# A change to a kernel

A Trainium2 kernel in raw Bass. Each change is traced through the code before it is run; then its result is given, and at the end why.

## The inputs

From the reference program:

~~~python
D_MODEL = 1024
BATCH = 1
SEQ = 512
DEPTH = 1
N_HEADS = 16
HEAD_DIM = 64
N_KV = 4
HPG = N_HEADS // N_KV
ATTN_DIM = N_HEADS * HEAD_DIM
KV_DIM = N_KV * HEAD_DIM
CMP_BLOCK = 32
CMP_STRIDE = 16
CMP_HIDDEN = 256
SEL_BLOCK = 64
N_SEL = 16
WINDOW = 512
Q_BLOCK = 128
FORCE_BONUS = 1e4
LRU_WIDTH = 1024
LRU_BLOCKS = 16
LRU_BW = LRU_WIDTH // LRU_BLOCKS
CONV_W = 4
LRU_C = 8.0
D_FF = -(-8 * D_MODEL // 768) * 256
IN_DIM = ATTN_DIM + 6 * KV_DIM + 3 * N_HEADS + 2 * LRU_WIDTH + 2 * D_MODEL
EPS = 1e-6
DEPTH_2 = 2
GRID_W = 64
ROPE_THETA = 10000.0
NEG_INF = -1e30
N_GROUPS = 4
GROUP_WIDTH = D_MODEL // N_GROUPS
MIX_WIDTH = N_GROUPS * GROUP_WIDTH
D_FF_2 = 256 * ((8 * D_MODEL // 3 + 255) // 256)
NA_HEAD_DIM = 64
NA_HEADS = GROUP_WIDTH // NA_HEAD_DIM
NA_KH = 8
NA_KW = 16
MLA_HEADS = 4
MLA_V = GROUP_WIDTH // MLA_HEADS
MLA_NOPE = 64
MLA_ROPE = 32
MLA_Q_RANK = D_MODEL // 4
MLA_KV_RANK = D_MODEL // 8
DIFF_HEADS = 4
DIFF_V = GROUP_WIDTH // DIFF_HEADS
def setup_inputs(seed=0):
    out = dict(first_inputs(seed))
    for name, value in second_inputs(seed + 1).items():
        if name != "x":
            out[name + "_2"] = value
    return out
def setup_inputs(seed=0):
    import zlib
    import numpy as np
    out = dict(_drawn_inputs(seed))
    spreads = {}
    factors = {'norm1_g': 4.44,
     'q_norm_g': 8.0,
     'k_norm_g': 8.0,
     'cmp_pos_k': 8.0,
     'cmp_b1_k': 8.0,
     'cmp_b2_k': 8.0,
     'cmp_b1_v': 6.263,
     'cmp_b2_v': 3.48,
     'lru_ba': 8.0,
     'lru_bi': 8.0,
     'norm2_g': 3.509,
     'na_q_norm_2': 4.889,
     'na_k_norm_2': 4.862,
     'mla_q_lat_norm_2': 4.467,
     'mla_q_norm_2': 5.121,
     'mla_k_norm_2': 4.423,
     'diff_q_norm_2': 5.297,
     'diff_k_norm_2': 7.058,
     'diff_subln_2': 2.979,
     'gqa_q_norm_2': 6.218,
     'gqa_k_norm_2': 5.61,
     'ffn2_norm_2': 2.892,
     't5_bias_2': 3.555,
     'na_rpb_2': 4.652}
    for name, (base, spread) in spreads.items():
        noise = np.random.default_rng([zlib.crc32(name.encode()), seed]).standard_normal(out[name].shape)
        drawn = base * np.exp(spread * noise) if base else spread * noise
        out[name] = __import__('jax').numpy.asarray(drawn.astype(out[name].dtype))
    for name, factor in factors.items():
        out[name] = (out[name] * factor).astype(out[name].dtype)
    return out
~~~

## The kernel

This version passes the check below. Parts that the changes do not touch are left out, as marked.

~~~python
from contextlib import ExitStack
import math
import numpy as np
import concourse.bass as bass
from concourse import mybir
F32 = mybir.dt.float32
F32R = mybir.dt.float32r
ACT = mybir.ActivationFunctionType
ALU = mybir.AluOpType
AX = mybir.AxisListType
P = 128
T = 512
TB = T // P
D = 1024
# ... lines 15 to 21 left out
NH, NG, HPG, HD = 16, 4, 4, 64
ATT = NH * HD
KV = NG * HD
# ... lines 25 to 35 left out
GRID = 64
ROWS = T // GRID
GW = 256
# ... lines 39 to 42 left out
MQ, MKV, MN, MR = 256, 128, 64, 32
MD = MN + MR
BUCKETS, MAXDIST = 32, 128
# ... lines 46 to 48 left out
        self.sem, self.total, self.base = sem, 0, 0
    def up(self, times=1, by=1):
        self.total += times * by
        return self.sem, by
    def at(self, n):
        return self.sem, n + self.base
    def all(self):
        return self.sem, self.total
# ... lines 57 to 59 left out
    rows, at = {}, [0, 0]
# ... lines 61 to 101 left out
        back = np.zeros((heads, len(chunks), P), f)
# ... lines 103 to 110 left out
    into, back = np.zeros((P, 8, 8), f), np.zeros((8, 8, P), f)
# ... lines 112 to 126 left out
    for o, cb in enumerate((0, 1, 3)):
# ... lines 128 to 148 left out
    row, col = angles(tok // GRID, 32), angles(tok % GRID, 32)
# ... lines 150 to 283 left out
        last = mm(out, whi, lo(kc), start=False, stop=stop and kc == kcs - 1)
# ... lines 285 to 287 left out
        s.base = s.total
# ... lines 289 to 294 left out
    def _(pe):
        pe.drain().then_inc(k.pe_finished.sem, 1)
        for other in ("scalar", "vector", "gpsimd"):
            pe.wait_ge(done[other], n)
    @k.block.scalar
    def _(act):
        act.drain().then_inc(k.act_finished.sem, 1)
        for other in ("tensor", "vector", "gpsimd"):
            act.wait_ge(done[other], n)
    @k.block.vector
    def _(dve):
        dve.drain().then_inc(k.dve_finished.sem, 1)
        for other in ("tensor", "scalar", "gpsimd"):
            dve.wait_ge(done[other], n)
    @k.block.gpsimd
    def _(pool):
        pool.drain().then_inc(k.pool_finished.sem, 1)
        for other in ("tensor", "scalar", "vector"):
            pool.wait_ge(done[other], n)
# ... lines 314 to 368 left out
        at = 0
# ... lines 370 to 381 left out
def ffn(k, scale, gain):
    nc = k.nc
    handover(k)
    with ExitStack() as mem:
        def sb(name, shape, dt=F32):
            return mem.enter_context(nc.sbuf_tensor(k.name(name), shape, dt))
        uhi, ulo = sb("uhi", [P, FC, T], F32R), sb("ulo", [P, FC, T], F32R)
        gate, up, th = sb("gate", [P, 2, T]), sb("up", [P, 2, T]), sb("th", [P, 2, T])
        n0, c0, loops = k.unit, k.chunk, FC // 2
        bank = [k.bank[(c0 + u) % 4] for u in range(4)]
        @k.block.tensor
        def _(pe):
            pe.wait_ge(*k.h_lo.all())
            with pe.Fori(0, loops) as i:
                for u in range(4):
                    pe.wait_ge(k.lo_split.sem, i * 4 + (n0 + u + 1))
                    pe.wait_ge(k.acc_read.sem, i * 4 + (c0 + u - 3))
                    products(k, bank[u][:, :], (n0 + u) % RING, KC, P, 0, lambda c: k.hhi[:, c, :],
                             lambda c: k.hlo[:, c, :]).then_inc(k.units_done.sem, 1)
# ... lines 401 to 446 left out
def project(k, chunks, into, heads):
# ... lines 448 to 451 left out
    bank = lambda c: k.bank[(c0 + c) % 4]
# ... lines 453 to 483 left out
    def _(act):
        for c in range(n + 1):
            act_splits(k, act, n0 + min(c, n - 1) + AHEAD)
            if c < n:
# ... lines 488 to 495 left out
                if "dup" in ch:
# ... lines 497 to 499 left out
                    nc.scalar.copy(hi[64:P, 0:T - 1], ch["dest"][64:P, 1:T]).then_inc(*k.dup_hi.up())
# ... lines 501 to 508 left out
    def _(dve):
        dve.wait_ge(*k.rinv_ready.all())
# ... lines 511 to 518 left out
        for c in range(n + 1):
            dve_splits(k, dve, n0 + min(c, n - 1) + AHEAD)
            if c < n:
                rows = chunks[c]["rows"]
                if c in dups and dups.index(c) >= 2:
                    dve.wait_ge(*k.dup_lo.at(dups.index(c) - 1))
                if c in turned and turned.index(c) >= 2:
                    dve.wait_ge(k.tiles_turned.sem, int(turn_end[turned.index(c) - 1]))
# ... lines 527 to 539 left out
        for e, src in enumerate(chunk["turn"][b:b + 4]):
# ... lines 541 to 544 left out
def copy_tiles(k, act, chunk):
    for b in range(0, len(chunk["turn"]), 4):
        j = k.copies
        k.copies += 1
        width = chunk["turn_rows"][1] - chunk["turn_rows"][0]
# ... lines 550 to 553 left out
def head_scales(k, rn, heads):
# ... lines 555 to 557 left out
    def _(act):
        act.wait_ge(*used)
        nc.scalar.activation(rn[0:heads, :], k.bank[4][0:heads, :], ACT.Sqrt, bias=k.eps[0:heads, 0:1])\
            .then_inc(*k.std_ready.up())
    ready = k.std_ready.all()
    @k.block.vector
    def _(dve):
        dve.wait_ge(*ready)
        nc.vector.reciprocal(rn[0:heads, :], rn[0:heads, :]).then_inc(*k.rn_ready.up())
def normalize(k, items, back, rn, heads, tmp=None):
# ... lines 568 to 573 left out
    def _(pe):
        pe.wait_ge(*k.rn_ready.all())
        def spread(i):
            if i >= 2:
                pe.wait_ge(*k.xn_done.at(i - 1))
            it = items[i]
            nc.tensor.matmul(k.bank[5 - i % 2][0:it["rows"], :], back[0:heads, it["norm"], 0:it["rows"]],
                             rn[0:heads, :], start=True, stop=True).then_inc(*k.spread_done.up())
# ... lines 582 to 593 left out
    def _(act):
        for i in range(n):
            it = items[i]
            if "reorder" in it:
                act.wait_ge(*k.xn_done.at(i + 1))
                nc.scalar.copy(it["reorder"][0], it["reorder"][1]).then_inc(*k.reordered.up())
            if "split" in it:
                act.wait_ge(*k.xn_done.at(i + 1))
                nc.scalar.copy(it["split"][0], it["out"]).then_inc(*k.lat_hi.up())
    @k.block.vector
    def _(dve):
        for i in range(n):
# ... lines 606 to 609 left out
            if i in ropes:
                r = ropes.index(i)
# ... lines 612 to 614 left out
            nc.vector.scalar_tensor_tensor(out=out, in0=it["src"], scalar=it["gain"],
# ... lines 616 to 627 left out
                    .then_inc(*k.rope_out.up())
                dve.wait_ge(*k.rope_out.at(r + 1))
            if "split" in it:
                s = splits.index(i)
# ... lines 632 to 679 stand in the diff
        for t in range(n + 1):
            while todo and t < n and todo[0][0] - 8 <= t:
                first, former, out, src, factor = todo.pop(0)
                if former >= 0:
# ... lines 684 to 736 stand in the diff
        act.wait_ge(*z_ready(use))
        nc.scalar.activation(zz(use), z(use), ACT.Square).then_inc(*act_ready.up())
    def on_act_tanh(act, use):
        act.wait_ge(*dve_ready.at(2 * use + 2))
        nc.scalar.activation(zz(use), zz(use), ACT.Tanh, scale=math.sqrt(2.0 / math.pi)).then_inc(*act_ready.up())
# ... lines 742 to 746 left out
    def on_dve_end(dve, use, link):
        dve.wait_ge(*act_ready.at(2 * use + 2))
        nc.vector.tensor_scalar(zz(use), zz(use), 0.5, 0.5, ALU.mult, ALU.add).then_inc(*link.up())
        dve.wait_ge(*link.all())
# ... lines 751 to 757 left out
        def _(sp):
            for b in range(TB):
                sp.dma_start(xtok[:, b, :], x[0, b * P:(b + 1) * P, :]).then_inc(k.x_landed, 16)
# ... lines 761 to 772 left out
        def _(dve):
            for t in range(2):
                dve.wait_ge(*k.vec_turned.at(t + 1))
                nc.vector.tensor_copy(k.vec[:, t, :], k.bank[6 + t][:, 0:P]).then_inc(*k.vec_ready.up())
            for e in range(2):
                dve.wait_ge(*k.t5_done.at(e + 1))
                nc.vector.tensor_scalar(k.t5row[0:4, e * T:(e + 1) * T], k.bank[4 + e][0:4, :], -1.0, None, ALU.mult)\
                    .then_inc(*k.t5_ready.up())
        @k.block.gpsimd
        def _(pool):
            pool.wait_ge(*k.t5_ready.at(2))
            pool.dma_start(k.t5_dram, k.t5row[0:4, :]).then_inc(k.tables_out, 16)
# ... lines 785 to 799 left out
        def _(pool):
            pool.wait_ge(k.tables_out, 32)
        handover(k)
def vector(k, name, row=0):
    t, at = k.rows[name]
    return k.vec[:, t, at + row:P]
def first_block(k, w):
    nc = k.nc
    with ExitStack() as block_mem:
        def sb(name, shape, dt=F32, mem=block_mem, side=None):
            return mem.enter_context(nc.sbuf_tensor(k.name(name), shape, dt, side=side))
        with ExitStack() as att_mem:
            def asb(name, shape, dt=F32):
                return sb(name, shape, dt, att_mem)
            qT, kT = asb("qT", [P, KC, T]), asb("kT", [P, 4, T])
            vals = [asb(f"vals{b}", [P, TB, KV]) for b in range(2)]
            gates = asb("gates", [P, TB, 3 * NH])
            kcmp, vcmp = asb("kcmp", [P, NG, 32]), asb("vcmp", [P, NG, HPG * HD])
            otok = asb("otok", [P, TB, ATT])
# ... lines 819 to 839 left out
def first_projection(k, mem, qT, kT, vals, gates, dhi, dlo):
    nc = k.nc
    sb = lambda name, shape: mem.enter_context(nc.sbuf_tensor(k.name(name), shape, F32))
    into, back = sb("into1", [P, 12, NORM1_HEADS]), sb("back1", [NORM1_HEADS, 12, P])
    rn, tmp, gain = sb("rn1", [NORM1_HEADS, T]), sb("proj", [P, 2, T]), sb("qgain", [P, 1])
    @k.block.gpsimd
    def _(pool):
        for tile, name in ((into, "into1"), (back, "back1")):
            pool.dma_start(tile[:, :, :], k.consts[name]).then_inc(*k.stage_landed.up(by=16))
    k.stage_ready = k.stage_landed.all()
    chunks = [dict(rows=P, dest=tmp[:, (4 * b + g) % 2, :], dup=(dhi[b][:, g, :], dlo[b][:, g, :]))
              for b in range(2) for g in range(NG)]
    chunks += [dict(rows=P, dest=qT[:, c, :], norm=c) for c in range(KC)]
    chunks += [dict(rows=P, dest=kT[:, c, :], norm=KC + c) for c in range(4)]
    for b in range(2):
        for c in range(2):
            chunks.append(dict(rows=P, dest=tmp[:, c, :], turn_rows=(0, P),
                               turn=[tmp[:, c, i * P:(i + 1) * P] for i in range(TB)],
                               tiles=vals[b][:, :, c * P:(c + 1) * P]))
    chunks.append(dict(rows=3 * NH, dest=tmp[0:3 * NH, 0, :], turn_rows=(0, 3 * NH),
                       turn=[tmp[0:3 * NH, 0, i * P:(i + 1) * P] for i in range(TB)], tiles=gates[:, :, :]))
# ... lines 861 to 863 left out
    def _(dve):
        nc.vector.tensor_scalar(gain[:, :], vector(k, "q_norm_g")[:, 0:1], -HD ** -0.5, None, ALU.mult)\
            .then_inc(*k.small_ready.up())
        dve.wait_ge(*k.small_ready.all())
    items = [dict(norm=c, rows=P, src=qT[:, c, :], out=qT[:, c, :], gain=gain[:, 0:1]) for c in range(KC)]
    items += [dict(norm=KC + c, rows=P, src=kT[:, c, :], out=kT[:, c, :],
                   gain=vector(k, "k_norm_g", 1 + c // 2)[:, 0:1]) for c in range(4)]
    normalize(k, items, back, rn, NORM1_HEADS)
def causal_attention(k, mem, qT, kT, vals, gates, otok):
    nc = k.nc
    sb = lambda name, shape: mem.enter_context(nc.sbuf_tensor(k.name(name), shape, F32))
    dist, bias = sb("dist", [P, T]), sb("bias", [P, 2, T])
    @k.block.gpsimd
    def _(pool):
# ... lines 878 to 898 stand in the diff
    @k.block.tensor
    def _(pe):
        for c in range(KC):
            if c >= 4:
                pe.wait_ge(*k.side_lo.at(c - 3))
            for b in range(TB):
                last = nc.tensor.transpose(k.bank[c % 4][:, b * P:(b + 1) * P], tok[:, b, c * P:(c + 1) * P],
                                           k.ident[:, :])
            last.then_inc(*k.side_turned.up())
    @k.block.scalar
    def _(act):
        for c in range(KC):
            act.wait_ge(*k.side_turned.at(c + 1))
            nc.scalar.copy(hi[:, c, :], k.bank[c % 4][:, :]).then_inc(*k.side_hi.up())
    @k.block.vector
    def _(dve):
        for c in range(KC):
            dve.wait_ge(*k.side_hi.at(c + 1))
            nc.vector.tensor_tensor(lo[:, c, :], k.bank[c % 4][:, :], hi[:, c, :].bitcast(F32), ALU.subtract)\
                .then_inc(*k.side_lo.up())
def spread(ap, n, at=None):
    dims = [list(d) for d in ap.ap]
    dims.insert(len(dims) if at is None else at, [0, n])
    return bass.AP(ap.tensor, ap.offset, dims)
def compress(k, w, mem, dhi, dlo, kcmp, vcmp, gates):
    nc = k.nc
    sb = lambda name, shape, dt=F32: mem.enter_context(nc.sbuf_tensor(k.name(name), shape, dt))
# ... lines 926 to 932 left out
    bias, kraw, ksq, kroot = sb("cbias", [P, 4]), sb("kraw", [P, cols]), sb("ksq", [P, cols]), sb("kroot", [P, cols])
# ... lines 934 to 937 left out
    def _(pool):
        w2 = w["cmp_w2_k"][0].rearrange("(c p) d -> p c d", p=P)
        for h in range(2):
            pool.dma_start(w2k[:, :, h * HD:(h + 1) * HD], w2).then_inc(*k.stage_landed.up(by=16))
        pool.dma_start(w2v[:, :, :], w["cmp_w2_v"][0].rearrange("(c p) d -> p c d", p=P))\
            .then_inc(*k.stage_landed.up(by=16))
        pool.dma_start(b2v[:, :], w["cmp_b2_v"]).then_inc(*k.stage_landed.up(by=16))
# ... lines 945 to 948 left out
    def _(pe):
        pe.wait_ge(*k.pos_lo.at(2))
        for b in range(2):
            if b == 1:
                pe.wait_ge(*k.z_ready.at(1))
# ... lines 954 to 977 left out
        pe.wait_ge(*k.rep_ready.at(1))
# ... lines 979 to 986 left out
    def _(act):
        for b in range(2):
            for e in range(2):
                last = nc.scalar.copy(phi[b][:, :, e], pos[b][:, 0:16])
            last.then_inc(*k.pos_hi.up())
        act_splits(k, act, n0 + 3 + AHEAD)
        nc.scalar.activation(gates[:, :, :], gates[:, :, :], ACT.Tanh, scale=0.5).then_inc(*k.gate_tanh.up())
# ... lines 994 to 1001 left out
        act.wait_ge(*k.rep_zero.at(1))
# ... lines 1003 to 1006 left out
        last.then_inc(*k.rep_ready.up())
# ... lines 1008 to 1011 left out
    def _(dve):
        for b in range(2):
            dve.wait_ge(*k.pos_hi.at(b + 1))
# ... lines 1015 to 1017 left out
            last.then_inc(*k.pos_lo.up())
        nc.vector.memset(rep[:, :, :, :, :], 0.0).then_inc(*k.rep_zero.up())
        nc.vector.memset(kcmp[:, :, :], 0.0).then_inc(*k.cmp_zero.up())
        nc.vector.memset(vcmp[:, :, :], 0.0).then_inc(*k.cmp_zero.up())
        dve_splits(k, dve, n0 + 3 + AHEAD)
        dve.wait_ge(*k.gate_tanh.at(1))
# ... lines 1024 to 1056 left out
    sb = lambda name, shape: mem.enter_context(nc.sbuf_tensor(k.name(name), shape, F32))
    bias, mask = sb("cmpbias", [P, TB, NH * 32]), sb("cmpmask", [P, TB, 32])
    s, pT = sb("cs", [P, 2, NH * 32]), sb("cpT", [P, 2, NH * 32])
    low, tot = sb("clow", [P, 2, NH]), sb("ctot", [P, 2, NH])
    @k.block.gpsimd
    def _(pool):
        pool.dma_start(bias[:, :, :], k.consts["cmpbias"]).then_inc(*k.stage_landed.up(by=16))
        pool.dma_start(mask[:, :, :], k.consts["cmpmask"]).then_inc(*k.stage_landed.up(by=16))
# ... lines 1065 to 1139 left out
        sb = lambda name, shape, dt=F32: mem.enter_context(nc.sbuf_tensor(k.name(name), shape, dt))
# ... lines 1141 to 1145 left out
        lam, cw, cb = vector(k, "lru_lambda"), vector(k, "conv_w"), vector(k, "conv_b")
        n0, c0 = k.unit, k.chunk
        bank = lambda c, e: k.bank[(c0 + 2 * c + e) % 4]
# ... lines 1149 to 1287 left out
        sb = lambda name, shape, dt=F32: mem.enter_context(nc.sbuf_tensor(k.name(name), shape, dt))
# ... lines 1289 to 1291 left out
        bank = lambda e: k.bank[(c0 + e) % 4]
# ... lines 1293 to 1337 left out
def mix(k, w, l):
    nc = k.nc
    handover(k)
    with ExitStack() as out_mem:
        def sb(name, shape, dt=F32, mem=out_mem, side=None):
            return mem.enter_context(nc.sbuf_tensor(k.name(name), shape, dt, side=side))
        with ExitStack() as qk, ExitStack() as kr_mem:
            qsb = lambda name, shape: sb(name, shape, F32, qk)
            qA, kA, qC, kC = (qsb(n, [P, 2, T]) for n in ("qA", "kA", "qC", "kC"))
            qD, kD, kr = qsb("qD", [P, 2, T]), qsb("kD", [P, T]), sb("kr", [P, T], F32, kr_mem, "right")
            vA, vB, vC, vD = qsb("vA", [P, 8, GW]), qsb("vB", [P, TB, GW]), qsb("vC", [P, TB, GW]), qsb("vD", [P, TB, P])
            lam, gain = qsb("lam", [P, P + 8]), qsb("gain", [P, 4])
            with ExitStack() as mem:
                msb = lambda name, shape, dt=F32: sb(name, shape, dt, mem)
                raw = msb("raws", [P, 9, T])
                into, back = msb("into2", [P, 14, NORM2_HEADS]), msb("back2", [NORM2_HEADS, 14, P])
# ... lines 1354 to 1364 left out
                with ExitStack() as vm:
                    tmp, gat = sb("vtmp", [P, 2, T], F32, vm), sb("gat", [P, 2, 8, P], F32, vm)
                    def values(i, rows, tiles):
                        return dict(rows=P, dest=tmp[:, i % 2, :], turn_rows=(0, P),
                                    turn=[tmp[:, i % 2, t * P:(t + 1) * P] for t in range(TB)], tiles=tiles)
                    def near(c):
# ... lines 1371 to 1375 left out
                        return dict(rows=P, dest=tmp[:, c, :], gather=moves, turn_rows=(0, P),
                                    turn=[gat[:, c, i, :] for i in range(8)], tiles=vA[:, :, c * P:(c + 1) * P])
# ... lines 1378 to 1391 left out
                def _(dve):
                    for i, (name, dim) in enumerate((("na_q_norm_2", 64), ("diff_q_norm_2", 32), ("gqa_q_norm_2", 64),
                                                     ("mla_q_norm_2", MD))):
                        nc.vector.tensor_scalar(gain[:, i:i + 1], vector(k, name, l)[:, 0:1], -float(dim) ** -0.5, None,
                                                ALU.mult).then_inc(*k.small_ready.up())
                    dve.wait_ge(*k.small_ready.all())
                with ExitStack() as tm:
# ... lines 1399 to 1417 left out
                    items += [dict(norm=10, rows=P, src=kD[:, :], out=kD[:, :], gain=one("gqa_k_norm_2"), rope=rope)]
                    normalize(k, items, back, rn, NORM2_HEADS, tmp)
                    diff_lambda(k, lam, l)
                    handover(k)
            qB, kB = qsb("qB", [P, 4, T]), qsb("kB", [P, 4, T])
            latent_heads(k, w, l, kr, qB, kB, vB, gain)
            handover(k)
            kr_mem.close()
            ytok = sb("ytok", [P, TB, D], side="right")
            with ExitStack() as mem:
                bias = sb("nabias", [P, 4, 3, 256], F32, mem)
                with ExitStack() as nm:
# ... lines 1430 to 1432 left out
                    def _(pool):
                        pool.wait_ge(k.tables_out, 32)
                        pool.dma_start(mask[:, :, :], k.consts["namask"]).then_inc(*k.stage_landed.up(by=16))
                        for a in range(8):
                            src = bass.AP(k.na_dram.tensor, (l * 60 + a) * 64, [[1, 16], [15 * 64, 4], [1, T]])
                            pool.dma_start(wide[16 * a:16 * a + 16, :, :, :].rearrange("p h r j -> p h (r j)"), src)\
                                .then_inc(*k.stage_landed.up(by=16))
                    loaded = k.stage_landed.all()
                    @k.block.vector
                    def _(dve):
                        dve.wait_ge(*loaded)
                        for h in range(4):
                            for o in range(3):
                                nc.vector.tensor_tensor(bias[:, h, o, :].rearrange("p (r j) -> p r j", j=32),
# ... lines 1447 to 1464 stand in the diff
                @k.block.gpsimd
                def _(pool):
                    pool.dma_start(t5[:, :, :], bass.AP(k.t5_dram.tensor, 0, [[1, P], [1024, 4], [1, 896]]))\
# ... lines 1468 to 1495 stand in the diff
        update(k, *add_product(k, lambda c: yhi[:, c, :], lambda c: ylo[:, c, :], [KC], 1.0, k.side_lo),
               vector(k, "ffn2_norm_2", KC * l), units=KC)
        handover(k)
def lambda_init(l):
    return 0.8 - 0.6 * math.exp(-0.3 * l)
def diff_lambda(k, lam, l):
    nc = k.nc
    s = lambda i, n=1: lam[:, P + i:P + i + n]
    @k.block.vector
    def _(dve):
        for i in range(2):
            a, b = lam[:, 64 * i:64 * i + 32], lam[:, 64 * i + 32:64 * i + 64]
            nc.vector.tensor_tensor_reduce(out=a, in0=a, in1=b, scale=1.0, scalar=0.0, op0=ALU.mult, op1=ALU.add,
                                           accum_out=s(i)).then_inc(*k.lam_dot.up())
    dots = k.lam_dot.all()
    @k.block.scalar
    def _(act):
        act.wait_ge(*dots)
        nc.scalar.activation(s(2, 2), s(0, 2), ACT.Exp).then_inc(*k.lam_exp.up())
    done = k.lam_exp.all()
    @k.block.vector
    def _(dve):
        dve.wait_ge(*done)
        nc.vector.tensor_tensor(s(4), s(3), s(2), ALU.subtract).then_inc(*k.lam_dot.up())
        dve.wait_ge(*k.lam_dot.all())
        nc.vector.tensor_scalar(s(5), s(4), -lambda_init(l), None, ALU.add)
def latent_heads(k, w, l, kr, qB, kB, vB, gain):
    nc = k.nc
    with ExitStack() as mem:
        sb = lambda name, shape, dt=F32: mem.enter_context(nc.sbuf_tensor(k.name(name), shape, dt))
        qraw, vt, sq = sb("qraw", [P, 4, T]), sb("vt", [P, 4, T]), k.sq
        into, back, rn = sb("intom", [P, 8, 8]), sb("backm", [8, 8, P]), sb("rnm", [8, T])
# ... lines 1528 to 1530 left out
        bank = lambda c: k.bank[(c0 + c) % 4]
        heads = [qraw[0:MD, h, :] for h in range(4)] + [kB[0:MD, h, :] for h in range(4)]
        @k.block.gpsimd
        def _(pool):
            for tile, name in ((into, "intom"), (back, "backm")):
                pool.dma_start(tile[:, :, :], k.consts[name]).then_inc(*k.stage_landed.up(by=16))
            for tile, name in ((cos, "mlacos"), (sin, "mlasin"), (rot, "mlarot")):
                pool.dma_start(tile[:, :], k.consts[name]).then_inc(*k.stage_landed.up(by=16))
# ... lines 1539 to 1542 left out
        def _(pe):
            pe.wait_ge(*k.lat_lo.all())
# ... lines 1545 to 1560 left out
        def _(act):
            for i in range(8):
# ... lines 1563 to 1567 left out
                nc.scalar.activation(sq[0:MD, i % 2, :], heads[i], ACT.Square).then_inc(*k.sq_ready.up())
# ... lines 1569 to 1572 left out
        def _(dve):
# ... lines 1574 to 1576 left out
            for h in range(4):
                dve.wait_ge(*k.lat_done.at(h + 1))
                nc.vector.tensor_copy(qraw[0:MD, h, :], bank(h)[0:MD, :]).then_inc(k.acc_read.sem, 1)
# ... lines 1580 to 1594 left out
def group_norms(k, l, ytok, yhi, ylo):
    nc = k.nc
    stage(k)
    with ExitStack() as mem:
        sb = lambda name, shape: mem.enter_context(nc.sbuf_tensor(k.name(name), shape, F32))
        sq, ms, yf = sb("ysq", [P, 2, D]), sb("yms", [P, TB, 8]), sb("yf", [P, 2, T])
# ... lines 1601 to 1605 left out
        def _(act):
            for u in range(TB):
                if u >= 2:
                    act.wait_ge(*k.y_sums.at(u - 1))
                nc.scalar.activation(sq[:, u % 2, :], ytok[:, u, :], ACT.Square).then_inc(*k.y_sq.up())
# ... lines 1611 to 1613 left out
            for c in range(KC):
# ... lines 1615 to 1617 left out
                src, out = k.bank[c % 4][:, :], yf[:, c % 2, T - 1::-1]
                if c < 2:
                    src = src.rearrange("p (b r j) -> p b r j", b=4, r=ROWS)
                    out = yf[:, c % 2, :].rearrange("p (r b j) -> p b r j", b=4, r=ROWS)[:, 3::-1, 7::-1, 15::-1]
                nc.scalar.activation(out, src, ACT.Identity, scale=gains[c]).then_inc(*k.yf_ready.up())
                act.wait_ge(*k.yf_ready.at(c + 1))
                nc.scalar.copy(yhi[:, c, :], yf[:, c % 2, :]).then_inc(*k.side_hi.up())
        @k.block.vector
        def _(dve):
# ... lines 1627 to 1636 left out
            nc.vector.reciprocal(ms[:, :, 0:7], ms[:, :, 0:7]).then_inc(*k.y_link.up())
# ... lines 1638 to 1675 left out
    def _(dve):
        for j in range(KC):
            write(dve, j)
def store_x(k, out):
    nc = k.nc
    handover(k)
    with ExitStack() as mem:
# ... lines 1683 to 1694 left out
        def _(act):
            for i in range(2 * TB):
                act.wait_ge(*k.x_turned.at(i + 1))
                nc.scalar.copy(xtok[:, i // 2, (i % 2) * T:(i % 2 + 1) * T], k.bank[i % 4][:, :])\
                    .then_inc(*k.x_copied.up())
        @k.block.sync
        def _(sp):
            for b in range(TB):
                sp.wait_ge(*k.x_copied.at(2 * b + 2))
                sp.dma_start(out[0, b * P:(b + 1) * P, :], xtok[:, b, :]).then_inc(k.x_stored, 16)
            sp.wait_ge(k.x_stored, 16 * TB)
SIGNALS = """hi_split lo_split units_done acc_read pe_finished act_finished dve_finished pool_finished x_new x_turned x_copied h_hi
# ... lines 1707 to 1713 stand in the diff
y_normed yf_ready lam_dot lam_exp""".split()
def build(nc, w, consts, out):
    with ExitStack() as ctx:
        sb = lambda n, shape, dt=F32: ctx.enter_context(nc.sbuf_tensor(n, shape, dt))
# ... lines 1718 to 1721 left out
        (k.hi_split, k.lo_split, k.units_done, k.acc_read, k.pe_finished, k.act_finished, k.dve_finished,
         k.pool_finished, k.x_new, k.x_turned, k.x_copied, k.h_hi, k.h_lo, k.sq_ready, k.sq_used, k.std_ready,
         k.rinv_ready, k.tanh_ready, k.silu_ready, k.u_ready, k.u_hi, k.u_lo, k.vec_zeroed, k.vec_turned, k.vec_ready,
# ... lines 1725 to 1731 stand in the diff
         k.wg_zero, k.xc_ready, k.lru_gates, k.lru_tanh, k.lru_root, k.lru_out, k.lru_link, k.sp_ready, k.sp_exp,
         k.merge_tanh, k.merge_sum, k.y_sq, k.y_sums, k.y_ms, k.y_root, k.y_link, k.y_normed, k.yf_ready, k.lam_dot,
         k.lam_exp) = k.signals
        k.unit = k.chunk = k.act_next = k.dve_next = k.phase = k.turns = k.copies = k.names = 0
# ... lines 1736 to 1742 left out
        k.bank = [ctx.enter_context(nc.psum_tensor(f"bank{i}", [P, T], F32)) for i in range(8)]
# ... lines 1744 to 1747 left out
        k.rinv, k.std, k.sq = sb("rinv", [P, T]), sb("std", [P, T]), sb("sq", [P, 2, T])
        k.ident, k.ones, k.mean64 = sb("ident", [P, P]), sb("ones", [P, P]), sb("mean64", [P, P])
        k.vec, k.eps = sb("vec", [P, 2, P]), sb("eps", [P, 1])
        k.t5_dram, k.na_dram = nc.dram_tensor("t5_by_distance", [4, 1024], F32).ap(), \
            nc.dram_tensor("na_by_offset", [LAYERS * 60 + 1, 64], F32).ap()
        k.block = ctx.enter_context(nc.Block())
        k.plan = plan_weights(k, w)
        k.rows, _ = vector_rows()
        with ExitStack() as mem:
            k.vecrows = mem.enter_context(nc.sbuf_tensor("vecrows", [P, 2, P], F32))
            k.t5 = mem.enter_context(nc.sbuf_tensor("t5", [BUCKETS, 4], F32))
# ... lines 1759 to 1772 left out
def load_tables(k, w, rpb, pad):
    nc = k.nc
    @k.block.vector
    def _(dve):
        nc.vector.memset(k.vecrows[:, :, :], 0.0).then_inc(*k.vec_zeroed.up())
        nc.vector.memset(pad[:, :], 0.0).then_inc(*k.small_ready.up())
        nc.vector.memset(k.eps[:, :], EPS)
    loads = []
    for n, (t, at) in k.rows.items():
        src = w[n]
        flat = src.rearrange(" ".join("abcd"[:len(src.shape)]) + " -> (" + " ".join("abcd"[:len(src.shape)]) + ")")
        total = flat.shape[0]
# ... lines 1785 to 1802 left out
    def _(act):
        act.wait_ge(*k.vec_zeroed.at(1))
        for dst, src in loads:
            act.dma_start(dst, src).then_inc(k.vec_landed, 16)
    @k.block.vector
    def _(dve):
        dve.wait_ge(k.vec_landed, k.vec_loads)
        dve.wait_ge(*k.small_ready.at(1))
        nc.vector.tensor_scalar(pad[0:LAYERS * 60, 16:47], rpb[:, :], -1.0, None, ALU.mult).then_inc(*k.small_ready.up())
    @k.block.gpsimd
    def _(pool):
        pool.wait_ge(*k.small_ready.at(2))
        pool.dma_start(k.na_dram, pad[:, :]).then_inc(k.tables_out, 16)
# ... lines 1816 to 1828 left out
    for group, values in ((w, {n: inputs[n] for n in _INS}), (consts, constants())):
# ... lines 1830 to 1838 left out
~~~

## The check

Each version is built for the chip and then run in the instruction-level simulator with its race detector on. The run must end, and the outputs must be finite and agree with the reference within bounds. A version can fail by a data race, a semaphore race, a deadlock, NaN or inf, wrong values, a read of memory that it has not written, or a refusal by the build. The simulator fills memory that was never written with NaN and refuses most reads of bytes that still belong to an earlier tile. The race detector takes semaphore waits and drains, with what follows from them, as order. Queue order serves between TensorE's matmuls and transposes, except in the row-tile case below; on another engine it does not order a compute instruction's write after an earlier compute instruction's read, whatever the distance. It also counts as data races, when nothing orders them, two engines on one PSUM bank and 32-partition quadrant, reads included; two matmuls from different row tiles of one tiling mode into one bank and quadrant; and two Pool instructions in which different Q7 cores both read or both write the same 16 partitions, the cores being counted from each operand's start partition. A wait on an engine's compute instruction covers its earlier compute instructions. Most reads of SBUF or PSUM bytes last written under another tensor's name are refused, padding included.

## Change 1, to the kernel above

~~~diff
--- before.py
+++ after.py
@@ -632,48 +632,53 @@
                 dve.wait_ge(*k.lat_hi.at(s + 1))
                 nc.vector.tensor_tensor(it["split"][1], it["out"], it["split"][0].bitcast(F32), ALU.subtract)\
                     .then_inc(*k.lat_lo.up())
-def attention(k, steps, mem, builds=()):
+def attention(k, groups, mem, builds=()):
     nc = k.nc
     stage(k)
-    n = len(steps)
     sb = lambda name, shape: mem.enter_context(nc.sbuf_tensor(k.name(name), shape, F32))
-    biased, prob, probT = sb("biased", [P, 3, T]), sb("prob", [P, 2, T]), sb("probT", [P, 2, T])
-    low, total, scale = sb("low", [P, 4]), sb("total", [P, 4]), sb("scale", [P, 4])
-    width = [s["width"] for s in steps]
+    prob, probT = sb("prob", [P, 2, T]), sb("probT", [P, 3, T])
+    low, total, scale = sb("low", [P, 8]), sb("total", [P, 4, TB]), sb("scale", [P, 4, TB])
+    biased, part = [sb("biased", [P, T]), sb("biased", [P, T]), k.std], k.sq[:, :, 0:TB * HD]
+    steps = [s for g in groups for s in g["steps"]]
+    n, ahead, back, late = len(steps), 3, 2, 6
+    width = [s[1].shape[1] if len(s[1].shape) == 2 else s[1].shape[1] * s[1].shape[2] for s in steps]
+    score = lambda t: k.bank[t % 4][:, 0:width[t]]
+    mixed = lambda g: k.bank[6 + g % 2]
+    adds = [g for g in range(len(groups)) if groups[g]["add"]]
     @k.block.tensor
     def _(pe):
         def scores(t):
-            s = steps[t]
-            if t >= 3:
-                pe.wait_ge(*k.exp_done.at(t - 2))
-            nc.tensor.matmul(k.bank[t % 3][:, 0:width[t]], s["q"], s["key"], start=True, stop=True)\
-                .then_inc(*k.qk_done.up())
+            q, key, _, _ = steps[t]
+            if t >= 4:
+                pe.wait_ge(*(k.exp_done if steps[t - 4][2] is None else k.low_done).at(t - 3))
+            nc.tensor.matmul(score(t), q, key, start=True, stop=True).then_inc(*k.qk_done.up())
         def turn(t):
             pe.wait_ge(*k.exp_done.at(t + 1))
             if t >= 2:
                 pe.wait_ge(*k.pt_copied.at(t - 1))
             for b in range(width[t] // P):
-                last = nc.tensor.transpose(k.bank[3 + t % 2][:, b * P:b * P + P], prob[:, t % 2, b * P:b * P + P],
+                last = nc.tensor.transpose(k.bank[4 + t % 2][:, b * P:b * P + P], prob[:, t % 2, b * P:b * P + P],
                                            k.ident[:, :])
             last.then_inc(*k.p_turned.up())
         def weigh(t):
+            g, e = divmod(t, TB)
             pe.wait_ge(*k.pt_copied.at(t + 1))
-            if t >= 2:
-                pe.wait_ge(*k.o_done.at(t - 1))
-            blocks = width[t] // P
-            for b in range(blocks):
-                last = nc.tensor.matmul(k.bank[5 + t % 2][:, 0:HD], probT[:, t % 2, b * P:b * P + P],
-                                        steps[t]["values"][b], start=b == 0, stop=b == blocks - 1)
+            if e == 0 and g >= 2:
+                pe.wait_ge(*k.o_read.at(g - 1))
+            values = steps[t][3]
+            for b, v in enumerate(values):
+                last = nc.tensor.matmul(mixed(g)[:, e * HD:(e + 1) * HD], probT[:, t % 3, b * P:b * P + P], v,
+                                        start=b == 0, stop=b == len(values) - 1)
             last.then_inc(*k.pv_done.up())
-        scores(0)
-        scores(1)
-        for t in range(n):
-            if t + 2 < n:
-                scores(t + 2)
-            turn(t)
-            if t >= 1:
-                weigh(t - 1)
-        weigh(n - 1)
+        for t in range(min(ahead, n)):
+            scores(t)
+        for t in range(n + back):
+            if t + ahead < n:
+                scores(t + ahead)
+            if t < n:
+                turn(t)
+            if t >= back:
+                weigh(t - back)
     @k.block.scalar
     def _(act):
         todo = list(builds)
@@ -684,53 +689,66 @@
                     act.wait_ge(*k.low_done.at(former + 1))
                 nc.scalar.activation(out, src, ACT.Copy, scale=factor).then_inc(*k.bias_ready.up())
             if t < n:
-                act.wait_ge(*k.low_done.at(t + 1))
+                g, e = divmod(t, TB)
+                if e == 0 and g >= 4:
+                    act.wait_ge(*k.scale_ready.at(g - 3))
                 if t >= 2:
                     act.wait_ge(*k.p_turned.at(t - 1))
-                src = k.bank[t % 3][:, 0:width[t]] if steps[t]["bias"] is None else biased[:, t % 3, 0:width[t]]
-                nc.scalar.activation(prob[:, t % 2, 0:width[t]], src, ACT.Exp, bias=low[:, t % 4:t % 4 + 1], scale=-1.0,
-                                     accum_out=total[:, t % 4:t % 4 + 1]).then_inc(*k.exp_done.up())
+                act.wait_ge(*k.low_done.at(t + 1))
+                src = score(t) if steps[t][2] is None else biased[t % 3][:, 0:width[t]]
+                nc.scalar.activation(prob[:, t % 2, 0:width[t]], src, ACT.Exp, bias=low[:, t % 8:t % 8 + 1], scale=-1.0,
+                                     accum_out=total[:, g % 4, e:e + 1]).then_inc(*k.exp_done.up())
             if t >= 1:
-                act.wait_ge(*k.p_turned.at(t))
-                if t >= 3:
-                    act.wait_ge(*k.pv_done.at(t - 2))
-                w = width[t - 1]
-                nc.scalar.copy(probT[:, (t - 1) % 2, 0:w], k.bank[3 + (t - 1) % 2][:, 0:w]).then_inc(*k.pt_copied.up())
+                v = t - 1
+                if v >= 3:
+                    act.wait_ge(*k.pv_done.at(v - 2))
+                act.wait_ge(*k.p_turned.at(v + 1))
+                nc.scalar.copy(probT[:, v % 3, 0:width[v]], k.bank[4 + v % 2][:, 0:width[v]])\
+                    .then_inc(*k.pt_copied.up())
     @k.block.vector
     def _(dve):
-        for t in range(n + 2):
+        def finish(g):
+            r = scale[:, g % 4, :]
+            dve.wait_ge(*k.pv_done.at(TB * (g + 1)))
+            nc.vector.reciprocal(r, total[:, g % 4, :]).then_inc(*k.scale_ready.up())
+            dve.wait_ge(*k.scale_ready.at(g + 1))
+            if groups[g]["factor"] is not None:
+                nc.vector.tensor_tensor(r, r, groups[g]["factor"], ALU.mult).then_inc(*k.factor_used.up())
+                dve.wait_ge(*k.factor_used.all())
+            out = groups[g]["out"]
+            if groups[g]["add"]:
+                a = adds.index(g)
+                if a >= 2:
+                    dve.wait_ge(*k.o_added.at(a - 1))
+                out = part[:, a % 2, :].rearrange("p (t d) -> p t d", t=TB)
+            nc.vector.tensor_tensor(out, mixed(g)[:, 0:TB * HD].rearrange("p (t d) -> p t d", t=TB), spread(r, HD),
+                                    ALU.mult).then_inc(*k.o_read.up())
+        for t in range(n + late):
             if t < n:
-                s = steps[t]
+                if t >= 3:
+                    dve.wait_ge(*k.exp_done.at(t - 2))
                 dve.wait_ge(*k.qk_done.at(t + 1))
-                if t >= 4:
-                    dve.wait_ge(*k.exp_done.at(t - 2))
-                col = low[:, t % 4:t % 4 + 1]
-                if s["bias"] is None:
-                    nc.vector.tensor_reduce(col, k.bank[t % 3][:, 0:width[t]], AX.X, ALU.min).then_inc(*k.low_done.up())
+                col, bias = low[:, t % 8:t % 8 + 1], steps[t][2]
+                if bias is None:
+                    nc.vector.tensor_reduce(col, score(t), AX.X, ALU.min).then_inc(*k.low_done.up())
                 else:
                     if builds:
-                        dve.wait_ge(*k.bias_ready.at(1 + max(i for i, b in enumerate(builds) if b[0] <= t)))
-                    nc.vector.tensor_tensor_reduce(out=biased[:, t % 3, 0:width[t]], in0=k.bank[t % 3][:, 0:width[t]],
-                                                   in1=s["bias"], scale=1.0, scalar=3e38, op0=ALU.add, op1=ALU.min,
-                                                   accum_out=col).then_inc(*k.low_done.up())
-            if t >= 2:
-                v = t - 2
-                s = steps[v]
-                r = scale[:, v % 4:v % 4 + 1]
-                dve.wait_ge(*k.pv_done.at(v + 1))
-                nc.vector.reciprocal(r, total[:, v % 4:v % 4 + 1]).then_inc(*k.scale_ready.up())
-                dve.wait_ge(*k.scale_ready.all())
-                if s["factor"] is not None:
-                    nc.vector.tensor_tensor(r, r, s["factor"], ALU.mult).then_inc(*k.scale_ready.up())
-                    dve.wait_ge(*k.scale_ready.all())
-                o = k.bank[5 + v % 2][:, 0:HD]
-                if s["add"]:
-                    dve.wait_ge(*k.o_done.at(v))
-                    ins = nc.vector.scalar_tensor_tensor(out=s["out"], in0=o, scalar=r, in1=s["out"], op0=ALU.mult,
-                                                         op1=ALU.add)
-                else:
-                    ins = nc.vector.tensor_scalar(s["out"], o, r, None, ALU.mult)
-                ins.then_inc(*k.o_done.up())
+                        made = 1 + max(i for i, b in enumerate(builds) if b[0] <= t)
+                        dve.wait_ge(*k.bias_ready.at(made))
+                    nc.vector.tensor_tensor_reduce(out=biased[t % 3][:, 0:width[t]], in0=score(t), in1=bias, scale=1.0,
+                                                   scalar=3e38, op0=ALU.add, op1=ALU.min, accum_out=col)\
+                        .then_inc(*k.low_done.up())
+            if t >= late and (t - late) % TB == TB - 1:
+                finish((t - late) // TB)
+    @k.block.gpsimd
+    def _(pool):
+        for a, g in enumerate(adds):
+            pool.wait_ge(*k.o_read.at(g + 1))
+            if a >= 1:
+                pool.wait_ge(*k.o_added.at(a))
+            out = groups[g]["out"]
+            nc.gpsimd.tensor_tensor(out, out, part[:, a % 2, :].rearrange("p (t d) -> p t d", t=TB), ALU.add)\
+                .then_inc(*k.o_added.up())
 def gelu_steps(k, z, zz, act_ready, dve_ready, z_ready):
     nc = k.nc
     def on_act(act, use):
@@ -878,21 +896,19 @@
         pool.dma_start(dist[:, :], k.consts["dist"]).then_inc(*k.stage_landed.up(by=16))
         pool.wait_ge(*k.stage_landed.all())
     handover(k)
-    steps, builds = [], []
+    groups, builds = [], []
     for h in range(NH):
         g, hh = divmod(h, HPG)
         c, r = (g // 2) * HPG + hh, (g % 2) * HD
         builds.append((8 * h, 8 * (h - 1) - 1 if h >= 2 else -1, bias[:, h % 2, :], dist[:, :],
                        2.0 ** (-8.0 * (h + 1) / NH)))
         for b in range(2):
-            for t in range(TB):
-                keys = (t + 1) * P
-                steps.append(dict(width=keys, q=qT[r:r + HD, c, t * P:(t + 1) * P],
-                                  key=kT[r:r + HD, 2 * b + g // 2, 0:keys], bias=bias[:, h % 2, T - keys:T],
-                                  values=[vals[b][:, i, g * HD:(g + 1) * HD] for i in range(t + 1)],
-                                  out=otok[:, t, h * HD:(h + 1) * HD], add=True,
-                                  factor=gates[:, t, 3 * h + 1 + b:3 * h + 2 + b]))
-    attention(k, steps, mem, builds)
+            groups.append(dict(
+                steps=[(qT[r:r + HD, c, t * P:(t + 1) * P], kT[r:r + HD, 2 * b + g // 2, 0:(t + 1) * P],
+                        bias[:, h % 2, T - (t + 1) * P:T], [vals[b][:, i, g * HD:(g + 1) * HD] for i in range(t + 1)])
+                       for t in range(TB)],
+                out=otok[:, :, h * HD:(h + 1) * HD], add=True, factor=gates[:, :, 3 * h + 1 + b]))
+    attention(k, groups, mem, builds)
 def turn_split(k, tok, hi, lo):
     nc = k.nc
     stage(k)
@@ -1447,18 +1463,18 @@
                                                         wide[:, h, :, 16 - 8 * o:48 - 8 * o],
                                                         mask[:, o, :].rearrange("p (r j) -> p r j", j=32), ALU.add)
                     handover(k)
-                steps = []
+                groups = []
                 for h in range(4):
                     r, c = (h % 2) * 64, h // 2
+                    heads = []
                     for u in range(TB):
                         cb = 3 - u
                         start = min(max(16 * cb - 8, 0), GRID - 32)
                         key = kA[r:r + 64, c, :].rearrange("p (r j) -> p r j", j=GRID)[:, :, start:start + 32]
-                        steps.append(dict(width=256, q=qA[r:r + 64, c, u * P:(u + 1) * P], key=key,
-                                          bias=bias[:, h, {0: 0, 3: 2}.get(cb, 1), :],
-                                          values=[vA[:, 2 * cb + e, h * 64:h * 64 + 64] for e in range(2)],
-                                          out=ytok[:, u, h * 64:h * 64 + 64], add=False, factor=None))
-                attention(k, steps, mem)
+                        heads.append((qA[r:r + 64, c, u * P:(u + 1) * P], key, bias[:, h, {0: 0, 3: 2}.get(cb, 1), :],
+                                      [vA[:, 2 * cb + e, h * 64:h * 64 + 64] for e in range(2)]))
+                    groups.append(dict(steps=heads, out=ytok[:, :, h * 64:h * 64 + 64], add=False, factor=None))
+                attention(k, groups, mem)
                 handover(k)
             with ExitStack() as mem:
                 t5 = sb("t5bias", [P, 4, 896], F32, mem)
@@ -1468,28 +1484,26 @@
                         .then_inc(*k.stage_landed.up(by=16))
                     pool.wait_ge(*k.stage_landed.all())
                 handover(k)
-                steps = []
+                groups = []
                 for h in range(4):
-                    for u in range(TB):
-                        steps.append(dict(width=T, q=qB[0:MD, h, u * P:(u + 1) * P], key=kB[0:MD, h, :], bias=None,
-                                          values=[vB[:, t, h * 64:h * 64 + 64] for t in range(TB)],
-                                          out=ytok[:, u, GW + h * 64:GW + h * 64 + 64], add=False, factor=None))
+                    groups.append(dict(steps=[(qB[0:MD, h, u * P:(u + 1) * P], kB[0:MD, h, :], None,
+                                               [vB[:, t, h * 64:h * 64 + 64] for t in range(TB)]) for u in range(TB)],
+                                       out=ytok[:, :, GW + h * 64:GW + h * 64 + 64], add=False, factor=None))
                 for h in range(4):
-                    for u in range(TB):
-                        for m in range(2):
-                            r = (h % 2) * 64 + m * 32
-                            steps.append(dict(width=T, q=qC[r:r + 32, h // 2, u * P:(u + 1) * P],
-                                              key=kC[r:r + 32, h // 2, :], bias=t5[:, h, u * P:u * P + T],
-                                              values=[vC[:, t, h * 64:h * 64 + 64] for t in range(TB)],
-                                              out=ytok[:, u, 2 * GW + h * 64:2 * GW + h * 64 + 64], add=m == 1,
-                                              factor=lam[:, P + 5:P + 6] if m else None))
+                    for m in range(2):
+                        r = (h % 2) * 64 + m * 32
+                        groups.append(dict(steps=[(qC[r:r + 32, h // 2, u * P:(u + 1) * P], kC[r:r + 32, h // 2, :],
+                                                   t5[:, h, u * P:u * P + T],
+                                                   [vC[:, t, h * 64:h * 64 + 64] for t in range(TB)])
+                                                  for u in range(TB)],
+                                           out=ytok[:, :, 2 * GW + h * 64:2 * GW + h * 64 + 64], add=m == 1,
+                                           factor=spread(lam[:, P + 5], TB) if m else None))
                 for h in range(4):
                     r = (h // 2) * 64
-                    for u in range(TB):
-                        steps.append(dict(width=T, q=qD[r:r + 64, h % 2, u * P:(u + 1) * P], key=kD[r:r + 64, :], bias=None,
-                                          values=[vD[:, t, r:r + 64] for t in range(TB)],
-                                          out=ytok[:, u, 3 * GW + h * 64:3 * GW + h * 64 + 64], add=False, factor=None))
-                attention(k, steps, mem)
+                    groups.append(dict(steps=[(qD[r:r + 64, h % 2, u * P:(u + 1) * P], kD[r:r + 64, :], None,
+                                               [vD[:, t, r:r + 64] for t in range(TB)]) for u in range(TB)],
+                                       out=ytok[:, :, 3 * GW + h * 64:3 * GW + h * 64 + 64], add=False, factor=None))
+                attention(k, groups, mem)
                 handover(k)
         yhi, ylo = sb("yhi", [P, KC, T], F32R), sb("ylo", [P, KC, T], F32R)
         group_norms(k, l, ytok, yhi, ylo)
@@ -1707,7 +1721,7 @@
 h_lo sq_ready sq_used std_ready rinv_ready tanh_ready silu_ready u_ready u_hi u_lo vec_zeroed vec_turned vec_ready
 t5_done t5_ready stage_landed dup_hi dup_lo gathered tiles_turned tiles_copied rn_ready xn_done spread_done rope_used
 rot_done rope_sin rope_out reordered lat_hi lat_lo lat_done kr_copied small_ready qk_done exp_done p_turned pt_copied
-pv_done o_done low_done scale_ready bias_ready pos_hi pos_lo rep_zero rep_ready cmp_zero gate_tanh bias_sum z_ready
+pv_done o_read o_added factor_used low_done scale_ready bias_ready pos_hi pos_lo rep_zero rep_ready cmp_zero gate_tanh bias_sum z_ready
 hid_ready gelu_act gelu_dve gelu_link cmp_k cmp_v kraw_ready ksq_ready kroot_ready kinv_ready cs_done cs_biased
 cs_ready cexp_done cp_ready cp_turned cp_copied co_done co_copied cs_link side_turned side_hi side_lo wg_zero xc_ready
 lru_gates lru_tanh lru_root lru_out lru_link sp_ready sp_exp merge_tanh merge_sum y_sq y_sums y_ms y_root y_link
@@ -1725,7 +1739,7 @@
          k.t5_done, k.t5_ready, k.stage_landed, k.dup_hi, k.dup_lo, k.gathered, k.tiles_turned, k.tiles_copied,
          k.rn_ready, k.xn_done, k.spread_done, k.rope_used, k.rot_done, k.rope_sin, k.rope_out, k.reordered, k.lat_hi,
          k.lat_lo, k.lat_done, k.kr_copied, k.small_ready, k.qk_done, k.exp_done, k.p_turned, k.pt_copied, k.pv_done,
-         k.o_done, k.low_done, k.scale_ready, k.bias_ready, k.pos_hi, k.pos_lo, k.rep_zero, k.rep_ready, k.cmp_zero,
+         k.o_read, k.o_added, k.factor_used, k.low_done, k.scale_ready, k.bias_ready, k.pos_hi, k.pos_lo, k.rep_zero, k.rep_ready, k.cmp_zero,
          k.gate_tanh, k.bias_sum, k.z_ready, k.hid_ready, k.gelu_act, k.gelu_dve, k.gelu_link, k.cmp_k, k.cmp_v,
          k.kraw_ready, k.ksq_ready, k.kroot_ready, k.kinv_ready, k.cs_done, k.cs_biased, k.cs_ready, k.cexp_done,
          k.cp_ready, k.cp_turned, k.cp_copied, k.co_done, k.co_copied, k.cs_link, k.side_turned, k.side_hi, k.side_lo,
~~~

### Trace

1. The hunks in order.
- `attention`: takes `groups` of four steps. `biased` becomes two tiles plus `k.std`; `part` is `k.sq[:, :, 0:256]`; `probT` has 3 slots, `low` 8 columns, `total` and `scale` [P,4,4]. Scores use banks 0-3, turns 4-5, outputs 6-7.
- PE: scores run 3 ahead, `weigh` 2 behind, four outputs per bank.
- ACT: new waits on `scale_ready`, `low_done`, `pv_done`; `accum_out` goes into `total[:, g % 4, e]`.
- DVE: `finish(g)` once per group, 6 steps late. Pool: a new body that adds `part` into `out`.
- Callers `causal_attention` and `mix`: build groups. `SIGNALS` and the unpacking: `o_done` becomes `o_read o_added factor_used`.

2. Names. In both lists the sequence is `pv_done, o_read, o_added, factor_used, low_done`, so the unpacking stays aligned. Two semaphores are added; the signals in the printed unpacking are far below the 256 that the Trainium skill gives a NeuronCore.

3. Space. Before: 6 KiB `biased`, 4 `prob`, 4 `probT`. After: 2+2 `biased`, 4 `prob`, 6 `probT`, again 14 KiB. The small tiles grow from 48 to 160 bytes. The total cannot be formed from the printed lines; growth is about a hundred bytes. "biased" is asked for twice, through `k.name(name)`, whose body is left out; `k.names = 0` points to a counter.

4. Do `k.std` and `k.sq` hold something live? Their printed uses are norm temporaries, and `k.rinv` is a separate tile. `handover(k)` precedes the three calls, with a drain on four engines, so old readers are finished. Inside, `biased[2]` is written by DVE before ACT reads the same width, and `part` is fully written by `finish` before Pool reads it. No stale read.

5. Score banks. `scores(t)` for t >= 4 waits for step t-4. With bias, DVE is the only reader and `low_done.at(t - 3)` counts that step. Without bias, ACT reads too, and `exp_done.at(t - 3)` covers it, with DVE's reduce before it by `act.wait_ge(*k.low_done.at(t + 1))`. At the switch in `mix` (t=16, bank 0) the test looks at step 12, which has no bias, so exp 13 is awaited: right. Row tiles differ between heads (rows 0, 64, or 32 apart), but two matmuls into one bank are separated by this wait.

6. `biased` and `low`. DVE step t waits `exp_done.at(t - 2)`, which is exp of t-3, the last user of slot t%3. Column t%8 was read by exp t-8. At t=3 the wait is for 1, exp of 0. Closed.

7. `prob` and the turn banks. Exp t waits `p_turned.at(t - 1)`, the turn of t-2 from the same slot. Turn t waits `exp_done.at(t + 1)` and `pt_copied.at(t - 1)`, the copy of t-2 out of bank 4 + t%2. Closed both ways.

8. `probT`, slot v%3. The copy of v waits `pv_done.at(v - 2)`, the weigh of v-3. `weigh(t)` waits `pt_copied.at(t + 1)`. Closed.

9. Output bank. Group 0 writes columns 0-63, 64-127, 128-191 and 192-255 of bank 6, each with its own `start`. The Trainium skill says a first matmul clears bits over the whole bank but not data; each column set has finished accumulating before the next starts, so no sum is lost. Group 2 returns to bank 6 and waits `o_read.at(1)`, `finish(0)`. DVE reads bank 6 after `pv_done.at(TB * (g + 1))`, while PE is in bank 7. No bank conflict.

10. `total` and `scale`. Exp of group 4 waits `scale_ready.at(1)`, the reciprocal of group 0. The reciprocal reads `total` after `pv_done`, which follows `pt_copied` and thus all four exps. Could the reciprocal of group 4 overwrite `scale` while DVE's multiply of group 0 still reads it? DVE queue order is not accepted for that. But `pv_done.at(20)` follows `weigh(16)`, which waited `o_read.at(3)`, so the multiply is complete. The factor multiply is fenced by `scale_ready.at(g + 1)` before and `factor_used.all()` after; the latter is read right after its own `up()`, on one engine.

11. `part` and Pool. DVE waits `o_added.at(a - 1)` for a >= 2, the add of a-2, the former user of slot a%2. Pool add a waits `o_read.at(g + 1)` and `o_added.at(a)`. In causal, adds 0 and 1 hit the same `otok` columns and the second waits for the first. In `mix`, m=0 writes `out` by DVE in group g, and m=1's add waits `o_read` of g+1, which covers it. Both Pool operands start at partition 0, in SBUF. The next phase: `mix` calls `handover`, which drains Pool; for `first_block` the following lines are left out, yet the earlier DVE writes to `otok` needed the same barrier, and the printed one covers Pool.

12. Deadlock by hand. `finish(0)` comes at DVE t=9, after low 9. It needs weigh 3, in PE trip 5 after `scores(8)` and `turn(5)`. `scores(8)` needs step 4; `turn(5)` needs exp 5, hence low 5: done. Low 9 needs `scores(9)` in PE trip 6, issued before `weigh(4)` (group 1, no `o_read` wait). In the middle, `weigh(8)` in PE trip 10 needs `finish(0)` at DVE t=9, whose inputs come from trips up to 6. ACT trip 16 needs `scale_ready` 1, also from t=9. `part` waits on Pool, which needs only earlier `o_read`. No cycle.

13. The last trips. With n=128 (causal), G=32: `finish(31)` is at t=133, and `range(n + late)` ends at 133. PE ends with weigh 127 at trip 129, ACT with copy 127 at trip 128. For n=16, `finish(3)` is at 21, the last trip. All sizes are multiples of 4 (16, 128, and 64 for the last call).

14. Bias builds. Build h is made at ACT t=8h-8 and waits low of step 8(h-1)-1, the last step of head h-2, which ACT already passed. Each head is still two groups of four, eight steps. DVE waits `made`. Closed.

15. Operands. `spread(r, HD)` gives [P,4,64] with step 0 last, against one PSUM input [P,4,64]. `gates[:, :, 3 * h + 1 + b]` is [P,4], matching token block e. `spread(lam[:, P + 5], TB)` yields [P,4] if an integer index drops its dim, as the 2-D forms elsewhere suggest. The `width` expression gives 8*32=256 for the near-attention key, (t+1)*128 for causal, and 512 otherwise. A Pool SBUF add is legal.

16. Values. `low` holds the minimum of the negated score, exp uses scale -1, and division and factor are applied once per row as before. The add moves to Pool, and each output still takes its addends in the same order.

17. Weighing. No unordered pair or cycle turned up. The riskiest access is DVE's reuse of `scale` across groups, closed by `pe.wait_ge(*k.o_read.at(g - 1))` seen through `pv_done`. What remains uncertain is the shape of `lam[:, P + 5]` and about a hundred bytes of space. The forecast is a pass.

Verdict before the run: it passes the check (chance of passing: 84 in 100).

### Result

The version passed the check.

## Why change 1 passed

A near version was refused by the build:

~~~text
AssertionError: ran out of SBUF while allocating tensor probT_127 (dt.float32[128, 3, 512]); need 6144B, have 4864B (base=208096, top=212960)
  line 1783, in build: mix(k, w, l)
  line 1506, in mix: attention(k, groups, mem)
  line 639, in attention: biased, prob, probT = sb("biased", [P, 3, T]), sb("prob", [P, 2, T]), sb("probT", [P, 3, T])
  line 638, in <lambda>: sb = lambda name, shape: mem.enter_context(nc.sbuf_tensor(k.name(name), shape, F32))
~~~

From that version to this one:

~~~diff
--- before.py
+++ after.py
@@ -637,7 +637,7 @@
     stage(k)
     sb = lambda name, shape: mem.enter_context(nc.sbuf_tensor(k.name(name), shape, F32))
-    biased, prob, probT = sb("biased", [P, 3, T]), sb("prob", [P, 2, T]), sb("probT", [P, 3, T])
+    prob, probT = sb("prob", [P, 2, T]), sb("probT", [P, 3, T])
     low, total, scale = sb("low", [P, 8]), sb("total", [P, 4, TB]), sb("scale", [P, 4, TB])
-    part = k.sq[:, :, 0:TB * HD]
+    biased, part = [sb("biased", [P, T]), sb("biased", [P, T]), k.std], k.sq[:, :, 0:TB * HD]
     steps = [s for g in groups for s in g["steps"]]
     n, ahead, back, late = len(steps), 3, 2, 6
@@ -696,5 +696,5 @@
                     act.wait_ge(*k.p_turned.at(t - 1))
                 act.wait_ge(*k.low_done.at(t + 1))
-                src = score(t) if steps[t][2] is None else biased[:, t % 3, 0:width[t]]
+                src = score(t) if steps[t][2] is None else biased[t % 3][:, 0:width[t]]
                 nc.scalar.activation(prob[:, t % 2, 0:width[t]], src, ACT.Exp, bias=low[:, t % 8:t % 8 + 1], scale=-1.0,
                                      accum_out=total[:, g % 4, e:e + 1]).then_inc(*k.exp_done.up())
@@ -736,5 +736,5 @@
                         made = 1 + max(i for i, b in enumerate(builds) if b[0] <= t)
                         dve.wait_ge(*k.bias_ready.at(made))
-                    nc.vector.tensor_tensor_reduce(out=biased[:, t % 3, 0:width[t]], in0=score(t), in1=bias, scale=1.0,
+                    nc.vector.tensor_tensor_reduce(out=biased[t % 3][:, 0:width[t]], in0=score(t), in1=bias, scale=1.0,
                                                    scalar=3e38, op0=ALU.add, op1=ALU.min, accum_out=col)\
                         .then_inc(*k.low_done.up())
~~~

Space is where this change could most easily have broken. The near version's message gives base=208096 with `biased` (6144 bytes) and `prob` (4096) already placed, so `attention` starts at 197856 there, under a top of 212960. `probT` needs 6144 and has 4864: 1280 short, and `low`, `total` and `scale` are still to come.

The passing version splits `biased` into a list: `[sb("biased", [P, T]), sb("biased", [P, T]), k.std]`. Its third slot is a tile allocated once in `build`, so 2048 bytes are not asked for. From the same start, 4096 + 6144 + 160 + 4096 = 14496, ending at 212352 before any padding: 608 bytes spare. The kernel before the change used 14336 + 48 = 14384.

The loan of `k.std` is ordered like the other slots. `dve.wait_ge(*k.exp_done.at(t - 2))` covers the exp of step t-3, the slot's last reader, and `act.wait_ge(*k.low_done.at(t + 1))` puts ACT's read after DVE's write. `handover(k)` stands before each call. The SBUF limit that decides the near version comes from the message; the waits come from the code.

On a chip. No chip run of this version is shown, and a pass in the simulator leaves that open.

The trace in hindsight. The forecast was right. Step 3 decided the tight point: 14 KiB of large tiles before and after, with 112 bytes more in small ones. It could not know the spare room; the near run gives it, 608 bytes after the change, so step 17's space doubt is settled. The pass also settles the doubt over the shape of `lam[:, P + 5]`.

Step 4 is false in "Their printed uses are norm temporaries": `k.std` has no printed use outside `attention`, only its allocation; its closing through `handover(k)` stands. Step 1 is false in "new waits on `scale_ready`, `low_done`, `pv_done`": of the three only the `scale_ready` wait is new. ACT already waited for `low_done.at(t + 1)`, which only moved, and for `pv_done`, whose count changed to suit three `probT` slots.

Step 3 rested on the left-out body of `k.name`, and step 11 on left-out lines after the causal call, inferred from what earlier code needed. Step 17 ranked the reuse of `scale` as riskiest, while the near run failed on space.

To carry over. When a change deepens one buffer in a nearly full SBUF, add the tiles of that scope before and after in bytes. If a slot is moved onto a tile that already exists, check that its old readers are finished and that the new slot has the same write and read waits.
